# A change to a kernel

A Trainium2 kernel in Tile. Each change is traced through the code before it is run; then its result is given, and at the end why.

## The inputs

From the reference program:

~~~python
D_MODEL = 1024
BATCH = 1
SEQ = 256
DEPTH = 2
CHUNK = 64
N_META = 16
N_PAD = CHUNK - N_META
N_MIXERS = 2
RMS_EPS = 1e-6
L2_EPS = 1e-6
GDN_QK_HEADS = 8
GDN_V_HEADS = 16
GDN_HEAD_DIM = 128
GDN_CONV = 4
GDN_KEY_DIM = GDN_QK_HEADS * GDN_HEAD_DIM
GDN_VAL_DIM = GDN_V_HEADS * GDN_HEAD_DIM
GDN_QKV_DIM = 2 * GDN_KEY_DIM + GDN_VAL_DIM
GDN_IN = GDN_QKV_DIM + GDN_VAL_DIM + 2 * GDN_V_HEADS
ML_HEADS = 4
ML_QK_DIM = 128
ML_V_DIM = 256
ML_GATE_CAP = 15.0
ML_QK_TOT = ML_HEADS * ML_QK_DIM
ML_V_TOT = ML_HEADS * ML_V_DIM
ML_IN = 2 * ML_QK_TOT + 2 * ML_V_TOT + 2 * ML_HEADS
FFN_DIM = 2816
FFN_CONV = 3
N_GDN_LAYERS = (DEPTH + 1) // 2
N_ML_LAYERS = DEPTH // 2
DEPTH_2 = 1
MEM_LEN = 256
CHUNK_2 = 128
SG_GROUPS = 8
SG_GROUP_DIM = 64
SG_WIDTH = SG_GROUPS * SG_GROUP_DIM
MLA_HEADS = 8
MLA_NOPE = 64
MLA_ROPE = 32
MLA_V = 64
MLA_QK = MLA_NOPE + MLA_ROPE
MLA_Q_RANK = 384
MLA_KV_RANK = 256
MLA_WIDTH = MLA_HEADS * MLA_V
MEM_HEADS = 4
MEM_HEAD_DIM = 128
N_BRANCH = 3
def setup_inputs(seed=0):
    out = dict(first_inputs(seed))
    for name, value in second_inputs(seed + 1).items():
        if name != "x":
            out[name + "_2"] = value
    return out
def setup_inputs(seed=0):
    import zlib
    import numpy as np
    out = dict(_drawn_inputs(seed))
    spreads = {}
    factors = {'ffn_conv_b': 4.093,
     'ffn1_norm_2': 5.904,
     'mix_norm_2': 5.487,
     'b_gate_2': 8.0,
     'sg_ln_g_2': 22.352,
     'sg_ln_b_2': 47.763,
     'sg_b_2': 3.609,
     'mla_cq_norm_2': 8.0,
     'mla_ckv_norm_2': 8.0,
     'mla_q_norm_2': 8.0,
     'mla_k_norm_2': 8.0,
     'mem_norm_2': 8.0,
     'mem_q_norm_2': 8.0,
     'mem_k_norm_2': 8.0,
     'ffn2_norm_2': 6.057}
    for name, (base, spread) in spreads.items():
        noise = np.random.default_rng([zlib.crc32(name.encode()), seed]).standard_normal(out[name].shape)
        drawn = base * np.exp(spread * noise) if base else spread * noise
        out[name] = __import__('jax').numpy.asarray(drawn.astype(out[name].dtype))
    for name, factor in factors.items():
        out[name] = (out[name] * factor).astype(out[name].dtype)
    return out
~~~

## The kernel

This version passes the check below. Parts that the changes do not touch are left out, as marked.

~~~python
from contextlib import ExitStack
import numpy as np
import concourse.bass as bass
import concourse.tile as tile
from concourse import mybir
F32 = mybir.dt.float32
F32R = mybir.dt.float32r
BF16 = mybir.dt.bfloat16
F16 = mybir.dt.float16
I32 = mybir.dt.int32
AF = mybir.ActivationFunctionType
ALU = mybir.AluOpType
AX = mybir.AxisListType
PSUM = bass.MemoryType.PSUM
D = 1024
# ... lines 16 to 18 left out
KD = D // 128
FF = 2816
KF = FF // 128
# ... lines 22 to 39 left out
def shape_constants():
# ... lines 41 to 44 left out
    for n, s in enumerate((1, 2, 4, 8, 16)):
        low = (i // (2 * s) == j // (2 * s)) & (i // s % 2 == 1) & (j // s % 2 == 0)
        c[:, CLV + n * 128:CLV + (n + 1) * 128] = low if n else (i == j) - 1.0 * low.T
        if n:
            c[:, CLVT + (n - 1) * 128:CLVT + n * 128] = low.T
    same = i // 16 == j // 16
# ... lines 51 to 67 left out
SM_BUFS = {"y": 4, "rstd": 1, "rstd2": 1, "sg0": 1, "sg1": 1, "ma0": 1, "mb0": 1, "mc0": 1, "ssq": 1, "nwv": 1, "nwa": 1}
NW = (0, 1, 1)
POOL_FIRST = (0, 4, 2, 2, 0, 0, 0)
# ... lines 71 to 73 left out
        self.on = False
        self.v = None
    def set(self, v=None):
        self.on, self.v = True, v
class Threads:
# ... lines 79 to 85 left out
        self.on = False
    def engine(self, key, eng):
        return Engine(self, key, eng)
# ... lines 89 to 115 left out
    def add(self, gens, first=True):
# ... lines 117 to 120 left out
        self.live = new + self.live if first else self.live + new
    def run(self, gens):
        self.on = True
        self.live = [[g, []] for g in gens]
# ... lines 125 to 135 left out
                if best is None or t < best[0]:
                    best = (t, e)
                if t <= self.clk["PE"]:
                    break
            e = best[1]
            self.clk["PE"] = max(self.clk["PE"], best[0])
            e[1] = next(e[0], self)
            if e[1] is self:
                self.live.remove(e)
        self.on = False
class Engine:
    def __init__(self, threads, key, eng):
        self.threads, self.key, self.eng = threads, key, eng
        self.ahead = False
    def __getattr__(self, name):
        f = getattr(self.eng, name)
        def call(*args, **kw):
            r = f(*args, **kw)
            th = self.threads
            if th.on and name != "dma_start":
                aps = [a for a in args if hasattr(a, "tensor")]
                kws = {k: v for k, v in kw.items() if hasattr(v, "tensor")}
                outs = [kws.pop(k) for k in ("out", "accum_out") if k in kws]
                if "out" not in kw:
                    outs.append(aps.pop(0))
                n = 1
                for d in outs[-1].shape[1:]:
                    n *= d
                if self.key == "PE":
                    n = n if aps[-1].dtype in (F16, BF16) else max(n, 256) if aps[-1].dtype != F32 else n * (2 if name == "transpose" else 4)
                th.note(self.key, outs, aps + list(kws.values()), n, self.ahead)
            return r
        return call
class Kern:
    def __init__(self, ctx, tc, ins, out):
        self.tc, self.nc, self.ctx = tc, tc.nc, ctx
        nc = tc.nc
        self.th = Threads()
        self.mem_done, self.half = Event(), Event()
        self.pause = [Event() for _ in range(3)]
        self.mwt = {}
        self.ready = {}
        self.V, self.A, self.PE, self.G = (self.th.engine(*e) for e in (
            ("V", nc.vector), ("A", nc.scalar), ("PE", nc.tensor), ("G", nc.gpsimd)))
        self.SY = nc.sync
        self.i = ins
        self.out = out
        self.const = self.pool(ctx, "const", 1)
        self.p_raw = self.pool(ctx, "praw", 3)
        self.p_hl = self.pool(ctx, "phl", 3)
        self.p_x = self.pool(ctx, "px", 8)
        self.p_h = self.pool(ctx, "ph", 14)
        self.p_s = self.pool(ctx, "psm", 2)
        self.p_t = self.pool(ctx, "ptiny", 2)
        self.lane = None
# ... lines 191 to 196 stand in the diff
        self.p_l = self.pool(self.gctx, "plane", 1)
        self.p_lp = self.pool(self.gctx, "planep", 1, space=PSUM)
    def pool(self, ctx, name, bufs, **k):
        return ctx.enter_context(self.tc.tile_pool(name=name, bufs=bufs, **k))
    def cst(self, shape, dt=F32, name=None, tag=None):
        return self.const.tile(shape, dt, name=name, tag=tag or name)
    def hslot(self, shape=(128, 2, T), dt=F32, name="hs"):
        return self.p_h.tile(list(shape), dt, tag="h", name=name)
    def xslot(self, dt=F32, name="x"):
        return self.p_x.tile([128, 2, T], dt, tag="x", name=name)
    def cslot(self, shape=(128, 4, 128), dt=F32, name="cs"):
        return self.p_c.tile(list(shape), dt, tag="c", name=name)
    def vslot(self, shape=(128, 2, T), dt=F32, name="kv"):
        return self.p_v.tile(list(shape), dt, tag="kv", name=name)
    def sm(self, n=T, name="y", tag="y", dt=F32):
        return (self.p_s if tag in ("y", "th") else self.p_s2).tile([128, n], dt, tag=tag, name=name, bufs=SM_BUFS.get(tag, 2))
    def tiny(self, shape, name, dt=F32):
        n = name if self.lane is None else f"{name}_{self.lane}"
        return self.p_t.tile(shape, dt, tag=n, name=name, bufs=2 if self.lane is None else 1)
    def lslot(self, kind, name, shape=(128, 2, 128), dt=F32):
        return self.p_l.tile(list(shape), dt, tag=f"{kind}{self.lane}", name=name, bufs=LANE_BUFS[kind])
    def ring(self, tag, name, shape=(128, 2, 128)):
        return self.p_l.tile(list(shape), F32, tag=tag, name=name, bufs=RING_BUFS[tag])
    def plane(self, name, shape=(128, 2, 128), dt=F32):
        t = self.p_lp.tile(list(shape), dt, tag=f"p{self.lane}", name=name)
        self.th.bank[f"p{self.lane}"] = t.tensor.name
        return t
    def ps(self, shape=(128, T), name="ps"):
        return self.pp.tile(list(shape), F32, tag="pp", name=name)
    def pcore(self, shape=(128, 4, 128), name="pcs"):
        return self.pc.tile(list(shape), F32, tag="pc", name=name)
    def bank(self, tag, shape, name):
        t = self.pb.tile(list(shape), F32, tag=tag, name=name)
        self.th.bank[tag] = t.tensor.name
        return t
    def mm(self, out, lhsT, rhs, start=True, stop=True):
        self.PE.matmul(out, lhsT, rhs, start=start, stop=stop, skip_group_check=True)
    def tr(self, out, in_, P=128):
        self.PE.transpose(out, in_, self.ident[:P, :P])
    def tt(self, out, a, b, op, eng=None):
        (eng or self.V).tensor_tensor(out, a, b, op)
    def stt(self, out, a, s, b, op0, op1):
        self.V.scalar_tensor_tensor(out, a, s, b, op0, op1)
    def ts(self, out, a, s1, op0, s2=None, op1=None):
        if s2 is None:
            self.V.tensor_scalar(out, a, s1, None, op0)
        else:
            self.V.tensor_scalar(out, a, s1, s2, op0, op1)
    def act(self, out, in_, func, **k):
        inst = self.A.activation(out, in_, func, **k)
        if self.ordered and func not in (AF.Copy, AF.Identity, AF.Square, AF.Abs):
            self.order(inst)
    def split(self, h, l, src):
        self.A.copy(h, src)
        self.tt(l, src, h.bitcast(F32), ALU.subtract)
    def pv(self, c):
        return self.pvt[:, c:c + 1]
    def rsqrt_small(self, shape, src, n, eps, P=128, tag="rq_y"):
# ... lines 255 to 257 left out
        self.ts(v[:P], src, 1.0 / n, ALU.mult, eps, ALU.add)
        self.ts(y[:P].bitcast(I32), v[:P].bitcast(I32), -0.5, ALU.mult, 1597463007.0, ALU.add)
        for _ in range(3):
            self.stt(a[:P], y[:P], -0.5, y[:P], ALU.mult, ALU.mult)
            self.tt(a[:P], a[:P], v[:P], ALU.mult)
            self.stt(y[:P], a[:P], 1.5, y[:P], ALU.add, ALU.mult)
        return y
    def log1p_exp_neg_abs(self, shape, x):
# ... lines 266 to 278 left out
        for k in range(7, 0, -1):
            self.stt(p[:], p[:], 2.0 / (2 * k + 1), q[:], ALU.add, ALU.mult)
        self.stt(p[:], p[:], 2.0, s[:], ALU.add, ALU.mult)
        return p
    def wload(self, w, k0, nk, c0, nc_, pieces=1, late=None, own=None, eng=None):
        key = w.tensor.name, k0, c0
        if key in self.ready:
            return self.ready.pop(key)
        tile = own or (lambda name, dt: (self.p_raw if name == "wraw" else self.p_hl).tile(
            [128, nk, nc_], dt, tag=name, name=name))
        r = tile("wraw", F32)
        self.A.ahead = self.V.ahead = self.G.ahead = True
        h, l = tile("wh", F32R), tile("wl", F32R)
        self.SY.dma_start(
            r[:], w[k0 * 128:(k0 + nk) * 128, c0:c0 + nc_].rearrange("(k p) c -> p k c", p=128))
        self.nload = getattr(self, "nload", 0) + 1
        every = POOL_EVERY[self.seg]
        if eng is not None:
            pass
        elif not self.ordered or self.mixing or self.nload <= self.near_load or every and self.nload % every == 0:
            eng, pieces = self.nc.gpsimd if self.ordered or self.mixing else self.G, 2
        else:
            eng = self.V
        sub = [(slice(k, k + nk // pieces), slice(None)) for k in range(0, nk, nk // pieces)] if nk >= pieces else [
            (slice(None), slice(c, c + nc_ // pieces)) for c in range(0, nc_, nc_ // pieces)]
        inst = self.A.copy(h[:], r[:])
        def low():
            for a, b in sub:
                eng.tensor_tensor(l[:, a, b], r[:, a, b], h[:, a, b].bitcast(F32), ALU.subtract)
        if late is None:
            low()
        else:
            if self.ordered:
                self.order(inst)
            late.append(low)
        self.A.ahead = self.V.ahead = self.G.ahead = False
        return h, l
    def linear(self, *args):
        for _ in self.linear_g(*args):
            pass
    def linear_g(self, w, c0, ncols, K, X, N, fn, ps=None):
        nm = ncols // 128
        ps = ps or [self.ps((128, N)) for _ in range(nm)]
        step = 1024 // ncols
        for k0 in range(0, K, step):
            nk = min(step, K - k0)
            h, l = self.wload(w, k0, nk, c0, ncols)
            for m in range(nm):
                c = slice(m * 128, m * 128 + 128)
                for k in range(nk):
                    x = X[k0 + k]
                    if isinstance(x, Event):
                        yield x
                        x = x.v
                    xh, xl = x
                    last = k0 + k == K - 1
                    yield [xl]
                    self.mm(ps[m][:], h[:, k, c], xh, k0 + k == 0, False)
                    self.mm(ps[m][:], h[:, k, c], xl, False, False)
                    self.mm(ps[m][:], l[:, k, c], xh, False, last)
        for m in range(nm):
            fn(m, ps[m][:])
# ... lines 341 to 347 stand in the diff
                    xh, xl = X[k0 + k]
                    yield [xl]
                    for j in range(3):
                        for n, p in part:
                            w = hl[n // 2][j == 1]
                            c = slice(n % 2 * 128, n % 2 * 128 + 128)
                            self.mm(p[:], w[:, k, c], xl if j == 2 else xh, k0 + k == j == 0, k0 + k == K - 1 and j == 2)
        if ready:
            yield ready
        for n, p in enumerate(ps):
            jobs[n // 2][2](n % 2, p[:])
    def linear_t(self, w, c0, ncols, K, X, spans, outs):
        step = min(K, 1024 // ncols)
        for k0 in range(0, K, step):
            nk = min(step, K - k0)
            h, l = self.wload(w, k0, nk, c0, ncols)
            for (o, P), out in zip(spans, outs):
                for k in range(nk):
                    xh, xl = (x[:, o:o + P] for x in X[k0 + k])
                    last = k0 + k == K - 1
                    self.mm(out, xh, h[:, k, :], k0 + k == 0, False)
                    self.mm(out, xl, h[:, k, :], False, False)
                    self.mm(out, xh, l[:, k, :], False, last)
    def setup(self):
        nc, i = self.nc, self.i
        self.tc.keep_in_program_order(nc.scalar.preload_act_table_set("exp_and_others"))
        self.c = self.cst([128, NKEEP], name="cc")
        x = i["x"][0]
        self.xt = [[self.hslot((128, 512), F32, "xt") for _ in range(2)] for t in range(3)]
        hf = [slice(n * 512, n * 512 + 512) for n in range(2)]
        for n in range(2):
            self.A.dma_start(self.xt[2][n][0:16], x[240:256, hf[n]])
            self.SY.dma_start(self.xt[1][n][:], x[112:240, hf[n]])
        for n in range(2):
            self.A.dma_start(self.xt[0][n][0:16], i["meta_tokens"][:, hf[n]])
            self.SY.dma_start(self.xt[0][n][16:128], x[0:112, hf[n]])
        self.norms = self.row_load(self.SY, [(i["norm_w"].rearrange("l s (k p) -> (l s k) p", p=128), 64)])
        self.eye = self.cst([128, 128], name="eye")
        self.ident = self.eye[:]
        self.G.memset(self.eye[:], 0.0)
        self.G.affine_select(out=self.eye[:], in_=self.eye[:], compare_op=ALU.not_equal, fill=1.0, base=0,
                             pattern=[[-1, 128]], channel_multiplier=1)
        self.tri = self.c[:, CTRI:CTRI + 128]
        self.zero = self.cst([128, 512], BF16, name="zero")
        self.G.memset(self.zero[:], 0.0)
        self.ones = self.cst([128, 128], name="ones")
        self.G.memset(self.ones[:], 1.0)
        self.eps = self.cst([128, 1], name="epst")
        self.G.memset(self.eps[:], EPS)
        self.pvt = self.cst([128, NVEC], name="pvt")
        self.identb = self.cst([128, 128], BF16, name="identb")
        self.G.tensor_copy(self.identb[:], self.ident)
        self.identh = self.cst([128, 128], F16, name="identh")
        self.G.tensor_copy(self.identh[:], self.ident)
        self.SY.dma_start(self.c[:], i["consts"][:, 0:NKEEP])
# ... lines 403 to 405 left out
        self.low = self.cst([128, 1, 128], BF16, name="low")
# ... lines 407 to 409 left out
    def masks(self):
# ... lines 411 to 414 left out
        for c, dst in ((CNEG, self.negb[:]), (CLV, self.low[:]), (CLV + 128, self.lvl[:, :, 1]), (CLVT, self.lvl[:, :, 0])):
# ... lines 416 to 479 left out
    def colsum(self, parts, N, tag="pc0"):
# ... lines 481 to 485 left out
    def rstd(self, r, x, n, newton=True):
        v, a = (self.sm(r.shape[1], name=t, tag=t)[:] for t in ("nwv", "nwa"))
        self.act(r, x, AF.Ln, scale=1.0 / n, bias=self.eps[:, 0:1])
        self.act(r, r, AF.Exp, scale=-0.5)
        if newton:
            self.ts(v, x, -0.5 / n, ALU.mult, -0.5 * EPS, ALU.add)
        if not newton:
            return
        self.tt(a, r, r, ALU.mult)
        self.tt(a, a, v, ALU.mult)
        self.stt(r, a, 1.5, r, ALU.add, ALU.mult)
    def xslots(self, N=T):
        xs = []
        for k in range(KD):
            t = self.p_x.tile([128, 2, T], F32R, tag="x", name="xhl")
            xs.append((t[:, 0, :N], t[:, 1, :N]))
        return xs
    def accumulate(self, acc, m, sq):
        if m == 0:
            return
        if m < KD - 1:
            self.tt(acc[0], acc[0], sq, ALU.add)
        else:
            acc.append(sq)
    def square(self, acc, m, x, N, tag):
        if m == 0:
            t = self.sm(N, "acc", f"{tag}0")
            acc.append(t[:])
        else:
            t = self.sm(N, "sq", f"{tag}1")
        self.act(t[:], x, AF.Square)
        self.accumulate(acc, m, t[:])
    def normed(self, src, wcol, r, N, before=lambda k: None):
        X = self.xslots(N)
        for k in range(KD):
            before(k)
            y = self.sm(N, "xn", "y")
            self.stt(y[:], src[k], self.pv(wcol + k), r[:], ALU.mult, ALU.mult)
            self.split(X[k][0], X[k][1], y[:])
        return X
    def token_scale(self, acc, N, done):
        yield self.part_done
        p = yield from self.colsum_end(0, acc[1])
        r = self.r = self.sm(N, "rstd", "rstd")
        self.rstd(r[:], p[:], D, NW[2])
        yield [r[:], "pc0"]
        p = self.bank("pc0", (128, 2, 128), "rtp")
        for t in range(2):
            self.tr(p[:, t, :], r[:, t * 128:t * 128 + 128])
        rt = self.rt = self.cst([128, 2], name="rtok", tag="al")
        self.V.tensor_copy(rt[:], p[:, :, 0])
        done.set()
    def sumsq(self, go, then):
        yield go
        yield ["pc0"]
        p = self.bank("pc0", (128, T), "rsp")
        self.by_rows(p, self.ss[:, 0, :], self.p_b1.tile([128, 4, 128], F32, tag="msq", name="rd", bufs=2))
        c = self.ssq = self.sm(T, "ssq", "ssq")
        self.V.tensor_copy(c[:], p[:])
        yield from then()
    def ffn_loads(self, w):
        return [(w, 0, 4, 0, 256), (w, 0, 4, FF, 256), (w, 4, 4, 0, 256)]
    def mix_begin(self, src, N):
        self.mw = [self.cslot((128, 2, T), F32, "mw") for _ in range(4)]
        self.macc, self.mcross, self.mwacc = [], [], []
        self.msrc = src
    def mix_tile(self, m, ps, wcol, N):
        if m == 3:
            self.half.set()
        if m == 5:
            self.table("natural_log_exp_and_others")
        w = self.mw[m // 2][:, m % 2, :N]
        self.square(self.macc, m, ps, N, "ma")
        self.act(w, ps, AF.Copy, scale=self.pv(wcol + m))
        self.square(self.mwacc, m, w, N, "mb")
        t = self.sm(N, "cross", "mc0" if m == 0 else "mc1")
        self.tt(t[:], self.msrc[m], w, ALU.mult)
        if m == 0:
            self.mcross.append(t[:])
        else:
            self.accumulate(self.mcross, m, t[:])
        if m == KD - 2:
            self.th.add([self.early([self.macc], N)])
    def prefetch(self, loads, late=None, eng=None):
        for w, *a in loads:
            self.ready[w.tensor.name, a[0], a[2]] = self.wload(w, *a[:4], late=late, own=a[4] if a[4:] else None, eng=eng)
    def warm(self, n, x):
        p = self.bank("pb0", (128, T), "warm")
        for _ in range(n):
            yield [x]
            self.mm(p[:, :x.shape[1]], self.ones[:], x)
    def mix_end(self, src, wcol, N, loads=(), late=1, full=True):
        late = len(loads) - late
        self.prefetch(loads[:late])
        yield self.part_done
        pm = yield from self.colsum_end(0, self.macc[1])
        pb = yield from self.colsum(self.mwacc, N, "pc1")
        yield ["pc2"]
        pa = yield from self.colsum(self.mcross, N, "pc2")
        r = self.sm(N, "rstd", "rstd")
        raw = []
        for k in range(KD):
            t = (self.hslot if full else self.xslot)(dt=F32R, name="xr")
            raw.append((t[:, 0, :N], t[:, 1, :N]))
        if N == T:
            yield from self.warm(5, self.macc[0])
        c = self.ssq[:, T - N:]
        r2 = self.r = self.sm(N, "rstd2", "rstd2")
        u = self.sm(N, "sqn", "y")
        w = [self.mw[k // 2][:, k % 2:k % 2 + 1, :N] for k in range(2)] + [self.mw[n][:, :, :N] for n in (1, 2, 3)]
        s2 = [self.hst[:, k:k + n, T - N:] for k, n in ((0, 1), (1, 1), (2, 2), (4, 2), (6, 2))]
        def residual(n):
            self.tt(w[n], w[n], r[:, None, :].to_broadcast([128, w[n].shape[1], N]), ALU.mult)
            self.tt(s2[n], s2[n], w[n], ALU.add)
        def high(*ks):
            for k in ks:
                self.act(raw[k][0], src[k], AF.Copy, scale=self.pv(wcol + k))
        def low(*ks):
            for k in ks:
                self.stt(raw[k][1], src[k], self.pv(wcol + k), raw[k][0].bitcast(F32), ALU.mult, ALU.subtract)
        with self.tc.manual_schedule(engines={mybir.EngineType.DVE, mybir.EngineType.Activation}):
            self.rstd(r[:], pm[:], D, NW[0])
            self.seg += 1
            self.near_load = 0
            residual(0)
            high(0)
            residual(1)
            high(1)
            low(0)
            residual(2)
            high(2, 3)
            low(1)
            wlow = []
            self.prefetch(loads[late:], wlow, self.V)
            residual(3)
            high(4, 5)
            low(2, 3)
            for f in wlow:
# ... lines 624 to 637 stand in the diff
        for k, (h, l) in enumerate(self.xslots(N)):
            y = self.sm(N, "xn", "y")
            self.stt(y[:], src[k], self.pv(wcol + k), self.r[:], ALU.mult, ALU.mult)
            self.split(h, l, y[:])
            X.append((h, l))
            yield X
    def scaled(self, p, N=S):
        y = self.sm(N, "py")
        self.tt(y[:], p, self.r[:], ALU.mult)
        return y[:]
    def embed(self):
        self.hst = self.cst([128, KD, T], name="hst")
        self.hs = [self.hst[:, k, :] for k in range(KD)]
        f = self.xt
        ss = self.cst([128, 2, 3], name="ss0")
        st = self.tiny([128, 2, 6], "ss1")
        mv = self.tiny([128, 2], "ss2")
        w = self.i["gdn_w_in"][0]
        X = self.xslots()
        def prefetch(*a):
            late = []
            self.ready[w.tensor.name, a[0], a[2]] = self.wload(w, *a, eng=self.V, late=late)
            return late
        with self.tc.manual_schedule(engines={mybir.EngineType.DVE}):
            self.V.memset(ss[:], 1.0)
            self.V.memset(ss[:, 1, 1:2], 0.0)
            for t in (2, 0):
                for n in range(2):
                    P = TT[t][1]
                    junk = self.vslot((128, 512), F32, "junk")
                    self.act(junk[:P], f[t][n][:P], AF.Square, accum_out=ss[:P, n, t:t + 1])
            for n in range(2):
                self.V.bn_stats(st[:, n, :], f[1][n][:])
            self.lane = "u1"
            p = self.plane("warm", (128, 512))
            for _ in range(35):
                self.mm(p[:], self.zero[:, :128], self.zero[:])
            self.lane = None
            self.V.bn_aggr(mv[:], st[:])
            self.stt(ss[:, 0, 1:2], mv[:, 0:1], mv[:, 0:1], mv[:, 1:2], ALU.mult, ALU.add)
            self.ts(ss[:, 0, 1:2], ss[:, 0, 1:2], float(D), ALU.mult)
            self.tt(ss[:, 0, :], ss[:, 0, :], ss[:, 1, :], ALU.add)
            self.ss = ss
            r = self.rsqrt_small([128, 3], ss[:, 0, :], D, EPS)
            rd = self.vslot((128, 3, 128), F32, "rd")
            for t, (o, P) in enumerate(TT):
                self.ts(rd[:P, t, :P], self.ident[:P, :P], r[:P, t:t + 1], ALU.mult)
            self.columns(self.norms, 0)
            low = {1: prefetch(0, KD, 6144, 32), 3: prefetch(0, 4, 1024, 256), 6: prefetch(4, 4, 1024, 256)}
            self.masks()
            for k in range(KD):
                self.lane = k % 4
                p = self.plane("xp", (128, T))
                for t, (o, P) in enumerate(TT):
                    self.mm(p[:, o:o + P], f[t][k // 4][:P, (k % 4) * 128:(k % 4) * 128 + 128], rd[:P, t, :P], t == 0, True)
                self.act(X[k][0], p[:], AF.Copy, scale=self.pv(k))
                self.stt(X[k][1], p[:], self.pv(k), X[k][0].bitcast(F32), ALU.mult, ALU.subtract)
                for fn in low.get(k, ()):
                    fn()
# ... lines 697 to 711 left out
    def row_product(self, w, c0, ncols, X, p, own=None):
        h, l = self.wload(w, 0, KD, c0, ncols, own=own)
# ... lines 714 to 718 left out
    def gdn_gates(self, X):
# ... lines 720 to 741 left out
        self.stt(g[:], ax, 0.0, l[:, :, 16:32], ALU.max, ALU.add)
        self.stt(g[:], g[:], -1.0, al[:, None, :].to_broadcast([128, 3, 16]), ALU.mult, ALU.mult)
        self.stt(lb[:], bx, 0.0, l[:, :, 0:16], ALU.min, ALU.subtract)
# ... lines 745 to 751 left out
        G = self.cst([128, 3, 16], name="Gc")
# ... lines 753 to 774 left out
        for n, (src, sgn) in enumerate(((Pq, 1.0), (G, 1.0), (G, -1.0))):
            if n < 2:
                self.A.copy(hi[:], src[:])
                self.V.tensor_copy(st[:, :, n * 32:n * 32 + 16], hi[:].bitcast(F32))
                self.tt(st[:, :, n * 32 + 16:n * 32 + 32], src[:], hi[:].bitcast(F32), ALU.subtract)
# ... lines 780 to 792 left out
    def conv4(self, ps, ct, out):
# ... lines 794 to 798 left out
        for s in (1, 2, 3):
            self.stt(y[:, s:], x[:, :T - s], w(3 - s), y[:, s:], ALU.mult, ALU.add)
# ... lines 801 to 805 left out
        else:
            self.stt(out, th[:], 1.0, y[:], ALU.add, ALU.mult)
    def gdn_proj(self, X, g):
        W = self.i["gdn_w_in"][0]
        qs, ks, v0, v1 = (self.vslot() for _ in range(4))
        for base, dst in ((1024 + g * 256, ks), (g * 256, qs), (2048 + g * 512, v0), (2304 + g * 512, v1)):
            yield from self.linear_g(W, base, 256, KD, X, T, lambda m, p: self.conv4(p, base // 128 + m, dst[:, m, :]))
# ... lines 813 to 845 left out
    def wy_inverse(self, B, n, top):
# ... lines 847 to 854 left out
        self.tt(Rm, B, bc(self.low[:, 0, :]), ALU.mult)
# ... lines 856 to 895 left out
        self.stt(Z[:], z[:], -1.0, idb, ALU.mult, ALU.add)
        yield [Z[:], Rm, f"p{lane}"]
        self.lane = lane
        r2 = self.plane("r2p")
        for h in range(n):
            self.mm(r2[:, h, :], Z[:, h, :], Rm[:, h, :], True, True)
        R2 = self.lslot("t", "R2")
        self.tt(R2[:], r2[:], Rm, ALU.add)
# ... lines 904 to 943 left out
    def gdn_core(self, q, c, kq, kqT, BA, bv, ss, state_of):
# ... lines 945 to 949 left out
        if c:
# ... lines 951 to 958 left out
            for h in range(2):
                self.stt(vi[:, h, :], ks[:, 0, h, :], self.cbg[:, h0 + h:h0 + h + 1], bv[:, h, :], ALU.mult, ALU.add)
# ... lines 961 to 975 left out
        def state():
# ... lines 977 to 980 left out
            if c:
                for h in range(2):
                    self.stt(S_[:, h, :], S_[:, h, :], self.gt[:, h0 + h:h0 + h + 1], sp[:, h, :], ALU.mult, ALU.add)
# ... lines 984 to 1100 left out
    def gdn(self, X):
# ... lines 1102 to 1113 left out
        on, zs, ot, Y = {}, [], [], []
# ... lines 1115 to 1185 left out
        def split(n, c):
            h, l = Y[n]
            self.act(h[:, :, c], zs[n][:, :, c], AF.Copy, scale=gw[:, 0:1])
            self.stt(l[:, :, c], zs[n][:, :, c], gw[:, 0:1], h[:, :, c].bitcast(F32), ALU.mult, ALU.subtract)
# ... lines 1190 to 1203 left out
        self.th.add([lane(n) for n in range(4)] + [first_chunks(), second_chunks(), gating()])
# ... lines 1205 to 1213 left out
    def gdn_z(self, X, n):
        z = (self.hslot if n < 6 else self.vslot)(name="zs")
        def gate(m, p):
            th = self.sm(name="zth", tag="th")
            self.act(th[:], p, AF.Tanh, scale=0.5)
            self.stt(z[:, m, :], th[:], 1.0, p, ALU.add, ALU.mult)
        yield from self.linear_g(self.i["gdn_w_in"][0], 4096 + n * 256, 256, KD, X, T, gate)
        return z
    def project_out(self, w, Y, nk, N, tile_fn, then=None):
# ... lines 1223 to 1232 left out
    def conv_ffn(self, X, l, N, lead):
        raw, todo = X
        i = self.i
        W = i["ffn_w_up"][l]
        NO = N - lead
        base = PV_FC + l * 176
        def conv(p, ct):
# ... lines 1240 to 1242 left out
            for s in (1, 2):
                if lead:
                    self.stt(y[:], p[:, lead - s:N - s], w(2 - s), y[:], ALU.mult, ALU.add)
                else:
                    self.stt(y[:, s:], p[:, :N - s], w(2 - s), y[:, s:], ALU.mult, ALU.add)
            return y
        Y = []
        for c in range(KF // 2):
# ... lines 1251 to 1263 left out
            if c == 0:
                yield from self.linears_g([(W, 0, gate), (W, FF, up)], KD, x, N)
                X = next(todo) and next(todo)
            else:
                for c0, fn in ((c * 256, gate), (FF + c * 256, up)):
                    ps = [self.bank(b, (128, N), "ps") for b in ("pc0", "pc1")] if c == 1 and fn is gate else None
                    yield from self.linear_g(W, c0, 256, KD, x, N, fn, ps)
# ... lines 1271 to 1281 left out
    def ml_gates(self, X, done):
        i = self.i
        W = i["ml_w_in"][0]
# ... lines 1285 to 1289 left out
        yield from self.row_product(W, 3072, 8, X, p)
# ... lines 1291 to 1311 left out
        self.stt(lf[:], ga[:, :, 4:8], 0.0, l[:], ALU.min, ALU.subtract)
# ... lines 1313 to 1343 left out
    def ml_head(self, h, q, k, v, og, nw, N, Y, done):
# ... lines 1345 to 1413 left out
        hl = self.hslot(dt=F32R, name="mhl")
# ... lines 1415 to 1417 left out
        for a, b, ts in ((0, 256, (0, 1)), (256, T, (2,))):
# ... lines 1419 to 1425 left out
            self.stt(y[:, :, lo:b], og[:, :, lo:b], 1.0, p[:, :, lo - a:], ALU.add, ALU.mult)
        for m in range(2):
            c = nw[:, 2 * h + m:2 * h + m + 1]
            u, uh, ul = (x[:, m, T - N:] for x in (y, hh, hl))
            self.act(uh, u, AF.Copy, scale=c)
            self.stt(ul, u, c, uh.bitcast(F32), ALU.mult, ALU.subtract)
            Y[2 * h + m].set((uh, ul))
        done.set()
    def mlstm(self, X, N):
        raw, todo = X
        raws = ("q", 0), ("k", 0), ("v", 0), ("v", 1)
        W = self.i["ml_w_in"][0]
# ... lines 1438 to 1441 left out
        at = lambda kind, n, m=None: (ev.setdefault((kind, n), Event()),
                                      lambda: tl[kind, n] if m is None else tl[kind, n][:, m, :])
# ... lines 1444 to 1446 left out
            for h in range(4)])
        def job(kind, n):
            t = tl[kind, n] = self.hslot(name="mog") if kind == "o" else self.cslot((128, 2, T), F32, "m" + kind)
            sc = 128.0 ** -0.5 if kind == "q" else 1.0
            base = dict(q=0, k=512, v=1024, o=2048)[kind]
            def take(m, p):
                if kind == "o":
                    self.act(t[:, m, T - N:], p, AF.Tanh, scale=0.5)
                elif (kind, n) in raws:
                    self.stt(t[:, m, :], p, sc, self.r[:], ALU.mult, ALU.mult)
                else:
                    self.act(t[:, m, :], p, AF.Copy, scale=sc)
                if m == 1:
                    ev[kind, n].set()
            return W, base + n * 256, take
        self.lane = None
        yield from self.linears_g([job("q", 0), job("k", 0)], KD, raw, T)
        X = next(todo) and next(todo)
        for kind, n in (("v", 0), ("v", 1), ("q", 1), ("k", 1), ("v", 2), ("v", 3), ("o", 0), ("o", 1), ("o", 2), ("o", 3)):
            w, c0, fn = job(kind, n)
            if kind == "o":
                yield from self.linear_g(w, c0, 256, KD, [(h[:, T - N:], l[:, T - N:]) for h, l in X], N, fn)
            else:
                yield from self.linear_g(w, c0, 256, KD, raw if (kind, n) in raws else X, T, fn)
                while len(X) < KD:
                    next(todo)
                    if len(X) in (5, 8):
                        break
        return Y
    def first(self):
        i = self.i
        X = self.embed()
        self.th.KC, self.th.LAG, self.th.SAME, self.th.PLAG = 0.8, 0.25, 0.18, 0.65
        Y = yield from self.gdn(X)
        self.th.KC, self.th.LAG, self.th.SAME, self.th.PLAG = 0.9, 0.25, 0.13, 0.6
        self.ordered = True
        self.gctx.close()
        self.pb = self.pool(self.ctx, "pb", 1, space=PSUM)
        self.pp = self.pool(self.ctx, "pp", 3, space=PSUM)
        self.p_v = self.pool(self.ctx, "pkv", 8)
        self.p_m = self.pool(self.ctx, "pm", 1)
        self.p_s2 = self.pool(self.ctx, "psm2", 2)
        b1 = ExitStack()
        self.p_b1 = self.pool(b1, "pb1", 1)
        self.p_c = self.pool(b1, "pcore", 12)
        self.lane = None
        vectors = self.vectors_b()
        self.th.add([self.sumsq(self.half, vectors)])
        self.mix_begin(self.hs, T)
        yield from self.project_out(i["gdn_w_out"][0], Y, 16, T, lambda m, p: self.mix_tile(m, p, 8, T))
        X = yield from self.mix_end(self.hs, 16, T, self.ffn_loads(i["ffn_w_up"][0]))
        Y = yield from self.conv_ffn(X, 0, T, 0)
        self.mix_begin(self.hs, T)
        yield from self.project_out(i["ffn_w_down"][0], Y, KF, T, lambda m, p: self.mix_tile(m, p, 24, T))
# ... lines 1501 to 1507 stand in the diff
        self.ordered = True
        self.th.add([self.mem_rows()])
        N = S + 2
        hs = [h[:, T - N:] for h in self.hs]
        self.mix_begin(hs, N)
        def then():
            yield from self.ml_heads
            self.mem_load(0, 1)
        yield from self.project_out(i["ml_w_out"][0], Y, 8, N, lambda m, p: self.mix_tile(m, p, 40, N), then)
        self.pause[0].set()
        X = yield from self.mix_end(hs, 48, N, self.ffn_loads(i["ffn_w_up"][1]))
        Y = yield from self.conv_ffn(X, 1, N, 2)
        hs = [h[:, NM:] for h in self.hs]
        self.mix_begin(hs, S)
        yield from self.project_out(i["ffn_w_down"][1], Y, KF, S, lambda m, p: self.mix_tile(m, p, 56, S))
        self.pause[1].set()
        X, _ = yield from self.mix_end(hs, PV_F1, S, self.ffn_loads(i["ffn1_w_gu_2"][0]), full=False)
        self.x2 = hs
        def extra(c):
            if c == 1:
                self.rope_tables()
                self.th.add([self.mem_keys()])
                self.mem_load(4, 5)
            elif c == 4:
                yield from self.mem_product(4, 5)
            elif c == 7:
                self.mem_load(6, 7)
            elif c == 9:
                yield from self.mem_product(6, 7)
                self.mem_done.set()
        Y = yield from self.swiglu_up(X, i["ffn1_w_gu_2"][0], extra, True)
        self.add_begin(PV_MIX)
        yield from self.project_out(i["ffn1_w_down_2"][0], Y, KF, S, lambda m, p: self.add_tile(m, p, 0.5))
        X = self.nextX
        yield self.mem_done
        b1.close()
        self.p_c = None
        self.p_b2 = self.pool(self.ctx, "pb2", 1)
        self.th.KC, self.th.LAG, self.th.SAME, self.th.PLAG = 0.9, 0.3, 0.13, 0.7
        yield from self.mixers(X)
        yield from self.last()
    def all(self, gen):
        while True:
            try:
                next(gen)
            except StopIteration as e:
                return e.value
    def swiglu_up(self, X, w, extra=None, late=False, ready=None):
        Y = []
        for c in range(KF // 2):
            gs = {}
            h = self.hidden(S)
            lo = self.hidden(S)
            def gate(m, p):
                gs[m] = self.sm(S, "sg", f"sg{m}")
                self.act(gs[m][:], self.scaled(p, S) if late else p, AF.Silu)
# ... lines 1564 to 1568 left out
            if c == 0:
                yield from self.linears_g([(w, 0, gate), (w, FF, up)], KD, X, S, ready)
            else:
                ps = [self.bank(b, (128, S), "ps") for b in ("pc0", "pc1")] if c == 1 else None
                yield from self.linear_g(w, c * 256, 256, KD, X, S, gate, ps)
                yield from self.linear_g(w, FF + c * 256, 256, KD, X, S, up)
# ... lines 1575 to 1577 left out
    def add_begin(self, wcol):
        self.macc, self.nextX, self.nextw = [], self.xslots(S), wcol
    def add_tile(self, m, ps, scale):
# ... lines 1581 to 1583 left out
        if scale == 0.5:
            y = self.sm(S, "ady", "y")
            self.stt(y[:], ps, scale, self.r[:], ALU.mult, ALU.mult)
            self.tt(x, x, y[:], ALU.add)
        else:
            self.stt(x, ps, scale, x, ALU.mult, ALU.add)
# ... lines 1590 to 1592 left out
        self.stt(l, x, w, h.bitcast(F32), ALU.mult, ALU.subtract)
# ... lines 1594 to 1596 left out
        elif m == KD - 1:
            self.scale_done = Event()
            self.seg += 1
            self.near_load = self.nload + POOL_FIRST[self.seg]
            self.th.add([self.token_scale(self.macc, S, self.scale_done)])
    def mem_prep(self):
# ... lines 1603 to 1612 left out
        r = self.rsqrt_small([128, 2], ss[:, 0, :], D, EPS)
# ... lines 1614 to 1616 left out
    def mem_rows(self):
# ... lines 1618 to 1620 left out
        for k in range(KD):
            tag = f"pb{k % 2}"
# ... lines 1623 to 1630 left out
            self.stt(x[:, 1, :], p[:], w, x[:, 0, :].bitcast(F32), ALU.mult, ALU.subtract)
# ... lines 1632 to 1634 left out
            r = self.p_raw.tile([128, 2, 512], F32, tag="wraw", name="wraw")
# ... lines 1636 to 1644 left out
    def mem_product(self, *js):
        for j in js:
            h, l = self.mwt.pop(j)
            if j % 4 == 0:
                yield ["pb0", "pb1"]
                self.mps = [self.bank(f"pb{t}", (128, 512), "memp") for t in range(2)]
# ... lines 1651 to 1692 left out
    def rope_tables(self):
# ... lines 1694 to 1710 left out
        for c in (c1, c2, c3):
            self.stt(a[:], n[:], -c, a[:], ALU.mult, ALU.add)
# ... lines 1713 to 1717 left out
    def linear_tg(self, w, c0, ncols, K, X, fn):
        ps = [self.ps((128, ncols), "pst") for _ in range(2)]
        step = min(K, 1024 // ncols)
        for k0 in range(0, K, step):
            nk = min(step, K - k0)
            h, l = self.wload(w, k0, nk, c0, ncols)
            for t in range(2):
                for k in range(nk):
                    xh, xl = X[k0 + k]
                    yield [xl]
                    xh, xl = (x[:, t * 128:t * 128 + 128] for x in (xh, xl))
                    last = k0 + k == K - 1
                    self.mm(ps[t][:], xh, h[:, k, :], k0 + k == 0, False)
                    self.mm(ps[t][:], xl, h[:, k, :], False, False)
                    self.mm(ps[t][:], xh, l[:, k, :], False, last)
        for t in range(2):
            fn(t, ps[t])
    def b2(self, tag, shape, name, bufs=1, dt=F32):
        return self.p_b2.tile(list(shape), dt, tag=tag, name=name, bufs=bufs)
    def latent(self, lat, wcol):
        acc = self.sm(S, "lacc", "ma0" if wcol == PV_CQ else "mb0")
        lat["acc"], lat["Y"] = acc, []
        def take(p):
            x = self.hslot((128, 2, S), F32R, "lat")
            n = len(lat["Y"])
            g = self.pv(wcol + n)
            self.act(x[:, 0, :], p, AF.Copy, scale=g)
            self.stt(x[:, 1, :], p, g, x[:, 0, :].bitcast(F32), ALU.mult, ALU.subtract)
# ... lines 1746 to 1939 left out
    def mixers(self, X):
        i = self.i
        W = i["w_in_2"][0]
# ... lines 1943 to 1980 left out
        yield from self.linears_g([(W, 1024, lambda m, p: take_q(p)), (W, 1408, lambda m, p: take_k(p))], KD, X, S)
        self.th.add([self.spatial(vs, us, ya, sg_done)])
        yield from self.linear_g(W, 1280, 128, KD, X, S, lambda m, p: take_q(p), [self.bank("pc0", (128, S), "ps")])
# ... lines 1984 to 1997 left out
        def sg_u(n):
            u = us[n][1] = self.vslot((128, 2, S), F32, "sgu")
            yield from self.linear_g(W, n * 256, 256, KD, X, S, lambda m, p: self.act(u[:, m, :], self.scaled(p), AF.Gelu))
            us[n][0].set()
        def late(g):
# ... lines 2003 to 2006 left out
        yield from late(self.linear_tg(W, 512, 512, KD, X, sg_v))
# ... lines 2008 to 2011 left out
        def gate(b, c, out):
            def take(m, p):
                self.act(out[m], self.scaled(p), AF.Tanh, scale=0.5, bias=self.pv(PV_BG + (b * 4 + c) * 2 + m))
            return self.linear_g(W, 2208 + (b * 4 + c) * 256, 256, KD, X, S, take)
# ... lines 2016 to 2020 left out
        for g in range(2):
# ... lines 2022 to 2034 left out
            if g == 0:
                yield from sg_u(0)
                yield from sg_u(1)
                yield from self.linear_tg(W, 1696, 512, KD, X, queries)
# ... lines 2039 to 2042 left out
        self.th.add([self.mla_lane(t, qT, kT, vt, branch_b, sg_done, rope_done, mla_done[t]) for t in range(2)] +
                    [self.mem_lane(qm, yc, sg_done, mem_done)])
# ... lines 2045 to 2047 left out
        def merge(b, c, th, last=False):
            def take(m, p):
                g = mg[c][:, m, :]
                if b == 0:
                    self.stt(g, th[m], 1.0, p, ALU.add, ALU.mult)
                    return
                y = self.sm(S, "bgy")
                self.stt(y[:], th[m], 1.0, p, ALU.add, ALU.mult)
                self.tt(g, g, y[:], ALU.add)
                if last:
# ... lines 2058 to 2061 left out
                    self.stt(l, g, 0.5, h.bitcast(F32), ALU.mult, ALU.subtract)
# ... lines 2063 to 2090 left out
    def last(self):
        i, hs, xt = self.i, self.x2, []
        self.th.add([self.tokens(hs, xt)])
        Y = yield from self.swiglu_up(self.nextX, i["ffn2_w_gu_2"][0], late=True, ready=self.scale_done)
        rh = self.cst([128, 2], name="rhalf", tag="db")
        self.ts(rh[:], self.rt[:], 0.5, ALU.mult)
        def take(t, p):
            x = xt[2 * t + n]
            self.stt(x[:], p[:], rh[:, t:t + 1], x[:], ALU.mult, ALU.add)
# ... lines 2100 to 2102 left out
def build(tc, ins, out):
    with ExitStack() as ctx:
        k = Kern(ctx, tc, ins, out)
        k.setup()
        with tc.manual_schedule(engines={mybir.EngineType.PE}):
# ... lines 2108 to 2113 left out
def kernel(**inputs):
# ... lines 2115 to 2122 left out
    out = nc.dram_tensor("out_0_dram", (S, D), F32, kind="ExternalOutput").ap()
# ... lines 2124 to 2126 left out
    return r.results[0]["out_0_dram"].reshape(1, S, D)
~~~

## The check

Each version is built for the chip and then run in the instruction-level simulator with its race detector on. The run must end, and the outputs must be finite and agree with the reference within bounds. A version can fail by a data race, a semaphore race, a deadlock, NaN or inf, wrong values, a read of memory that it has not written, or a refusal by the build. The simulator fills memory that was never written with NaN and refuses most reads of bytes that still belong to an earlier tile. Tile gives a tile its slot at its first write; tiles of one tag take their slots in the order in which the code first writes them, while other ready work may be reordered; a deadlock over slots is found when the kernel is built.

## Change 1, to the kernel above

~~~diff
--- before.py
+++ after.py
@@ -191,6 +191,7 @@
         self.ordered = False
         self.mixing = False
         self.near_load = self.seg = 0
+        self.mid = None
         self.gctx = ExitStack()
         self.pp = self.pool(self.gctx, "pq", 2, space=PSUM)
         self.p_v = self.pool(self.gctx, "pkvg", 8)
@@ -341,7 +342,10 @@
     def linears_g(self, jobs, K, X, N, ready=None):
         ps = [self.ps((128, N)) for _ in range(3)] + [self.bank("pc2", (128, N), "ps")]
         for k0 in range(0, K, 4):
-            hl = [self.wload(w, k0, 4, c0, 256) for w, c0, fn in jobs]
+            hl = [self.wload(w, k0, 4, c0, 256, eng=self.V if k0 and self.mid else None) for w, c0, fn in jobs]
+            if k0 and self.mid:
+                self.mid()
+                self.mid = None
             both = list(enumerate(ps))
             for part in [both] if k0 + 4 < K else [both[:2], both[2:]]:
                 for k in range(4):
@@ -624,14 +628,16 @@
                 f()
             residual(4)
             high(6, 7)
-            low(4, 5)
-            self.tt(u[:], pb[:], r[:], ALU.mult)
-            self.stt(u[:], pa[:], 2.0, u[:], ALU.mult, ALU.add)
-            low(6, 7)
-            self.tt(u[:], u[:], r[:], ALU.mult)
-            self.tt(c, u[:], c, ALU.add)
-            self.rstd(r2[:], c, D, NW[1])
-        self.near_load = self.nload + POOL_FIRST[self.seg]
+            low(4, 5, 6, 7)
+        def token_scale():
+            with self.tc.manual_schedule(engines={mybir.EngineType.DVE, mybir.EngineType.Activation}):
+                self.tt(u[:], pb[:], r[:], ALU.mult)
+                self.stt(u[:], pa[:], 2.0, u[:], ALU.mult, ALU.add)
+                self.tt(u[:], u[:], r[:], ALU.mult)
+                self.tt(c, u[:], c, ALU.add)
+                self.rstd(r2[:], c, D, NW[1])
+            self.near_load = self.nload + POOL_FIRST[self.seg]
+        self.mid = token_scale
         return raw, self.scaled_operand(src, wcol, N) if full else None
     def scaled_operand(self, src, wcol, N):
         X = []
@@ -1501,7 +1507,7 @@
         W = i["ml_w_in"][0]
         X = yield from self.mix_end(self.hs, 32, T, [
             (W, 0, KD, 3072, 8, lambda name, dt: self.cst((128, KD, 8), dt, name, f"m{name}")),
-            (W, 0, 4, 0, 256), (W, 0, 4, 512, 256), (W, 4, 4, 0, 256)], 1)
+            (W, 0, 4, 0, 256), (W, 0, 4, 512, 256), (W, 4, 4, 0, 256)])
         self.ordered = False
         self.mixing = False
         Y = yield from self.mlstm(X, S + 2)
~~~

### Trace

1. The diff, hunk by hunk.
 - `Kern.__init__`: adds the slot `self.mid = None`.
 - `linears_g`: the second `wload` pair (k0 = 4) gets `eng=self.V` while `self.mid` is set. Then `self.mid()` runs once and the slot is cleared. It touches tags `wraw`, `wh`, `wl`, the three `pp` banks and bank `pc2`.
 - `mix_end`: `low(4, 5)` and `low(6, 7)` become one call. The token-scale arithmetic moves into a closure, run later. It touches `u` (tag `y`), `pa` (bank `pc2`), `pb` (bank `pc1`), `r`, `r2`, `c` (a slice of `ssq`), `nwv`, `nwa` and `near_load`.
 - `first`: drops the argument `1`, which equals the default `late=1`. No effect.

2. Does every closure run, and before its consumer? The loop `for k0 in range(0, K, 4)` with K = KD = 8 has two trips, k0 = 0 and k0 = 4. On trip 0, `k0 and self.mid` is false. On trip 4 it is the closure, so it runs once. The four `mix_end` calls are followed by `conv_ffn`, `mlstm`, `conv_ffn` and `swiglu_up`. Each opens with `linears_g` on KD. The later `linears_g` calls, in `mixers` and `last`, find `mid` as None, so `eng` is None as before. No closure is lost or run twice.

3. Are the closure's variables still the right ones? `u`, `r`, `r2`, `c`, `pa` and `pb` are locals of one `mix_end` call, and no line after the closure rebinds them. `self.seg` was already raised inside the manual block, and `POOL_FIRST[self.seg]` is read later in the same segment. `near_load` counts from a later `nload`, which only chooses between GpSimd and VectorE for subtractions. GpSimd would touch `r`, `h` and `l` in SBUF, so both engines are legal. This closes.

4. The operands are the ones the removed lines had. `tt(u, pb, r)` and `stt(u, pa, 2.0, u)` each have one PSUM input. The Trainium skill's PSUM page allows VectorE at most one tensor input from PSUM, so both are legal.

5. Who reads `self.r`, now `r2` and unwritten until trip 4? In `linears_g` the output functions run after both trips, so `scaled` and the `stt` with `self.r[:]` in `take` come after the closure. `scaled_operand` is a generator whose body first runs at `next(todo) and next(todo)`, after `linears_g`. On the main path every read follows the write.

6. Could another thread read `self.r` in between? In `mlstm`, lines 1438 to 1446 add threads, and `ml_gates` calls `row_product(W, 3072, 8, X, p)`. Its operand can hardly be the scaled list, which does not exist yet, so it would need the scale afterwards; lines 1291 to 1311 are left out. By the visible loop the main thread resumes for k = 3 after xl3 and then runs straight into the wload and the closure, without a yield. A product over eight k needs xl7. In `mix_end`, xl7 comes after the wlow subtractions, `residual(4)` and four lows. The thread choice takes the first thread whose estimated time is not past the PE clock, and otherwise the smallest, so main at k = 3 comes before the gate thread as long as xl7 is estimated later than the PE clock. This is likely safe, but the printed lines do not settle it.

7. Bank `pc2`. `pa = yield from self.colsum(self.mcross, N, "pc2")` lives there, and `linears_g` opens `self.bank("pc2", ...)` as ps[3]. Pool `pb` has one buffer per tag. On trip 0 the first matmul with n = 3 writes ps[3] at k = 0, j = 0. In code order the read of `pa` comes later, at trip 4. Does the matmul overwrite `pa`? The new tile gets its slot at its first write, only when `pa` is released, and the release depends on every accessor, the late `stt` included. So no race and no foreign read: the matmul waits for the `stt`.

8. Does that wait close a cycle? PE keeps program order, so after ps[3] all trip-0 matmuls wait for `stt(u, pa, ...)`. That needs `u` from `pb` and `r`. `pb` and `pa` come from matmuls before `linears_g`, and `r` comes from `rstd` on `pm`. None needs a trip-0 matmul.

9. The VectorE order. Before the closure, trip 4 loads (w, 4, 4, FF). The tags `wh` and `wl` have three slots, filled by (0,4,0), (0,4,FF) and (4,4,0). The fourth load therefore needs the slot of (0,4,0), freed by the trip-0 matmuls, which wait for the `stt`. Its subtraction stands on VectorE ahead of the `stt` in code. If VectorE had to keep that order, it would be a deadlock.
 The subtraction is outside any VectorE manual block: `build` names only PE, and the closure's block starts after the wload. Work that is not ready may be passed by ready work. So the `tt` and `stt` can be placed while the subtraction awaits its slot, then `pa` is released and PE continues. How a manual block treats instructions before its start is not printed.

10. ScalarE. The copy into `wh` waits for the same slot and stands before Ln and Exp of `rstd(r2)`. Those come after the `stt` and do not gate it, so even strict order on ScalarE closes no cycle. In the `mlstm` case `self.ordered` is False when they run, so `order(inst)` is skipped. Table loads are inserted per activation, as the Trainium skill's ScalarE page states, so the values hold.

11. Slots of the small tiles. `u` has tag `y` with four buffers, and its first write moves to trip 4. Between `mix_end` and there the printed main lines write no `y` tile. `nwv` and `nwa` have one buffer each, and their writers stay in order. `r` (tag `rstd`) has no new writer before the closure reads it. In `conv_ffn` and `swiglu_up`, `pc1` is next taken at c = 1, after the closure. `ssq` is read by the next `mix_end` only.

12. Weighing. Values are unchanged and the accesses are ordered by tile dependences. The riskiest access is the late read of `pa` in `pc2`, behind a VectorE subtraction that waits on the matmuls it blocks. It is closed by that subtraction lying outside the manual block, so ready work may pass it. A strict reading of manual order would give a deadlock at build. A hidden early read of `self.r` by the gate thread is the lesser risk. The forecast is a pass, with a deadlock as the main alternative.

Verdict before the run: it passes the check (chance of passing: 58 in 100).

### Result

The version passed the check.

## Why change 1 passed

A near version deadlocked:

~~~text
DeadlockException: Deadlock detected!
Tile ps_6070 (needed by I-6074, InstMatmult from kernel.py::153) is waiting for a slot of tag 'pc2' of pool 'pb' (bufs=1); all of that tag's slots are held by rsp_5988.
Tile wraw_6309 (needed by I-6312, InstDMACopy from kernel.py::292) is waiting for a slot of tag 'wraw' (without tag= or offset=, a tile's tag is its name) of pool 'praw' (bufs=3); all of that tag's slots are held by wraw_6042, wraw_6221, wraw_6252.
Tile wh_6043 (needed by I-6046, InstTensorCopy from kernel.py::153) is waiting for a slot of tag 'wh' (without tag= or offset=, a tile's tag is its name) of pool 'phl' (bufs=3); all of that tag's slots are held by wh_5971, wh_5977, wh_6027.
[cut]
~~~

From that version to this one (the hunks that bear on the fault; one other is left out):

~~~diff
--- before.py
+++ after.py
@@ -342,5 +343,8 @@
         ps = [self.ps((128, N)) for _ in range(3)] + [self.bank("pc2", (128, N), "ps")]
         for k0 in range(0, K, 4):
-            hl = [self.wload(w, k0, 4, c0, 256) for w, c0, fn in jobs]
+            hl = [self.wload(w, k0, 4, c0, 256, eng=self.V if k0 and self.mid else None) for w, c0, fn in jobs]
+            if k0 and self.mid:
+                self.mid()
+                self.mid = None
             both = list(enumerate(ps))
             for part in [both] if k0 + 4 < K else [both[:2], both[2:]]:
@@ -545,5 +549,5 @@
         yield from then()
     def ffn_loads(self, w):
-        return [(w, k, 4, c, 256) for k in (0, 4) for c in (0, FF)]
+        return [(w, 0, 4, 0, 256), (w, 0, 4, FF, 256), (w, 4, 4, 0, 256)]
     def mix_begin(self, src, N):
         self.mw = [self.cslot((128, 2, T), F32, "mw") for _ in range(4)]
@@ -575,5 +579,5 @@
             yield [x]
             self.mm(p[:, :x.shape[1]], self.ones[:], x)
-    def mix_end(self, src, wcol, N, loads=(), late=2, full=True):
+    def mix_end(self, src, wcol, N, loads=(), late=1, full=True):
         late = len(loads) - late
         self.prefetch(loads[:late])
@@ -616,23 +620,23 @@
             high(2, 3)
             low(1)
-            wlow = [[], []]
-            self.prefetch(loads[late:late + 1], wlow[0], self.V)
+            wlow = []
+            self.prefetch(loads[late:], wlow, self.V)
             residual(3)
             high(4, 5)
             low(2, 3)
-            for f in wlow[0]:
+            for f in wlow:
                 f()
             residual(4)
             high(6, 7)
-            self.prefetch(loads[late + 1:], wlow[1], self.V)
             low(4, 5, 6, 7)
-            for f in wlow[1]:
-                f()
-            self.tt(u[:], pb[:], r[:], ALU.mult)
-            self.stt(u[:], pa[:], 2.0, u[:], ALU.mult, ALU.add)
-            self.tt(u[:], u[:], r[:], ALU.mult)
-            self.tt(c, u[:], c, ALU.add)
-            self.rstd(r2[:], c, D, NW[1])
-        self.near_load = self.nload + POOL_FIRST[self.seg]
+        def token_scale():
+            with self.tc.manual_schedule(engines={mybir.EngineType.DVE, mybir.EngineType.Activation}):
+                self.tt(u[:], pb[:], r[:], ALU.mult)
+                self.stt(u[:], pa[:], 2.0, u[:], ALU.mult, ALU.add)
+                self.tt(u[:], u[:], r[:], ALU.mult)
+                self.tt(c, u[:], c, ALU.add)
+                self.rstd(r2[:], c, D, NW[1])
+            self.near_load = self.nload + POOL_FIRST[self.seg]
+        self.mid = token_scale
         return raw, self.scaled_operand(src, wcol, N) if full else None
     def scaled_operand(self, src, wcol, N):
@@ -1504,5 +1508,5 @@
         X = yield from self.mix_end(self.hs, 32, T, [
             (W, 0, KD, 3072, 8, lambda name, dt: self.cst((128, KD, 8), dt, name, f"m{name}")),
-            (W, 0, 4, 0, 256), (W, 0, 4, 512, 256), (W, 4, 4, 0, 256), (W, 4, 4, 512, 256)])
+            (W, 0, 4, 0, 256), (W, 0, 4, 512, 256), (W, 4, 4, 0, 256)])
         self.ordered = False
         self.mixing = False
~~~

The easiest place to break is PSUM tag `pc2`, one buffer. `pa` sits there until `self.stt(u[:], pa[:], 2.0, u[:], ALU.mult, ALU.add)`. The first trip of `linears_g` writes a new `pc2` tile, so PE, in program order, waits for that `stt`. The fourth weight load needs one of three `wh` slots, freed only by those matmuls.

In the near version the fourth load was in the same `manual_schedule` block for DVE and Activation. `self.prefetch(loads[late + 1:], wlow[1], self.V)` and the second `wlow` loop preceded the `stt`. That block's order made the `stt` wait for the fourth load. The message shows the two slot waits of the cycle: `ps_6070` waits for `pc2`, held by `rsp_5988` (likely `pa`); `wh_6043` waits for `wh`, held by `wh_5971`, `wh_5977`, `wh_6027`.

Here `loads[late:]` holds one load, the third in `wh`/`wl`. The fourth is made in `linears_g` by `hl = [self.wload(...)` , outside any DVE or Activation block; `build` names only PE. `token_scale` opens its own block afterwards, so its `stt` may be placed while the fourth load awaits its slot. Rules: slot at first write and the reordering of ready work are stated under the check; that a manual block keeps its own order, and that its work may pass work outside it, is borne out by the near version's deadlock and this pass together, since the message names no block. The run on a chip: not run.

The trace in hindsight. Step 9 decided it: the fourth subtraction lies outside the manual block, so the `stt` can pass it. Steps 7 and 8 supply the other half, the `pc2` wait.



Step 9 left open how a manual block treats earlier instructions outside it; the result settles that they do not hold it up here. Step 6 rested on left-out lines of `ml_gates` and `mlstm` and called an early read of `self.r` only likely safe; the simulator found no such fault. Step 11 likewise covered only printed lines. The deadlock weighed in step 12 is the near version's fault, and this version does not have it.

To carry over. When a late PSUM reader is moved past a weight load whose slot is freed by matmuls waiting on that reader's bank, check whether the load's subtraction and the reader share one manual-schedule block that lists their engine: sharing it, with the load written first, closes the cycle; here, separate placement leaves the reader free to pass.
